# A change to a kernel

A Trainium2 kernel in raw Bass. Each change is traced through the code before it is run; then its result is given, and at the end why.

## The inputs

From the reference program:

~~~python
D_MODEL = 1024
BATCH = 1
SEQ = 512
DEPTH = 1
CHUNK = 64
N_META = 16
Q_BLOCK = 128
EPS = 1e-6
GLA_HEADS = 4
GLA_DK = 64
GLA_DV = 128
GLA_GATE_RANK = 16
GLA_TAU = 16.0
GLA_QK = GLA_HEADS * GLA_DK
GLA_VW = GLA_HEADS * GLA_DV
MLA_HEADS = 4
MLA_Q_RANK = 256
MLA_KV_RANK = 128
MLA_NOPE = 128
MLA_ROPE = 64
MLA_V = 128
MLA_OUT = MLA_HEADS * MLA_V
ROPE_BASE = 10000.0
D_MIX = GLA_VW + MLA_OUT
IN_WIDTHS = (GLA_QK, GLA_QK, GLA_VW, GLA_VW, GLA_GATE_RANK, MLA_Q_RANK, MLA_KV_RANK, MLA_ROPE)
D_IN = sum(IN_WIDTHS)
N_GROUPS = 8
EXPERTS_PER_GROUP = 8
N_EXPERTS = N_GROUPS * EXPERTS_PER_GROUP
TOP_K = 2
D_EXPERT = 512
MOE_BLOCK = 128
HG_HEADS = 8
HG_DK = 64
HG_DV = 64
HG_WIDTH = HG_HEADS * HG_DK
CONV_WIDTH = 512
CONV_K = 3
N_BRANCH = 2
PEER_HEADS = 8
PEER_NKEYS = 128
PEER_N = PEER_NKEYS * PEER_NKEYS
PEER_QDIM = 256
PEER_HALF = PEER_QDIM // 2
PEER_TOPK = 16
PEER_BLOCK = 128
IN_SPLITS = [HG_WIDTH] * 4 + [CONV_WIDTH] * 3 + [N_BRANCH * D_MODEL]
def setup_inputs(seed=0):
    out = dict(first_inputs(seed))
    for name, value in second_inputs(seed + 1).items():
        if name != "x":
            out[name + "_2"] = value
    return out
def setup_inputs(seed=0):
    import zlib
    import numpy as np
    out = dict(_drawn_inputs(seed))
    spreads = {}
    factors = {'mla_q_norm': 4.65,
     'mla_kv_norm': 3.791,
     'router_group_b': 11.61,
     'router_expert_b': 12.656,
     'hg_lb_logits_2': 4.142,
     'hg_out_norm_g_2': 12.171,
     'norm_final_g_2': 23.859,
     'gla_b_a': 3.236,
     'gla_out_norm': 6.238,
     'ffn_norm': 3.574,
     'norm_ffn_g_2': 10.805}
    for name, (base, spread) in spreads.items():
        noise = np.random.default_rng([zlib.crc32(name.encode()), seed]).standard_normal(out[name].shape)
        drawn = base * np.exp(spread * noise) if base else spread * noise
        out[name] = __import__('jax').numpy.asarray(drawn.astype(out[name].dtype))
    for name, factor in factors.items():
        out[name] = (out[name] * factor).astype(out[name].dtype)
    return out
~~~

## The kernel

This version passes the check below. Parts that the changes do not touch are left out, as marked.

~~~python
import math
from contextlib import ExitStack
import numpy as np
import concourse.bass as bass
from concourse import mybir
F32 = mybir.dt.float32
U32 = mybir.dt.uint32
I32 = mybir.dt.int32
ACT = mybir.ActivationFunctionType
ALU = mybir.AluOpType
AX = mybir.AxisListType
P = 128
D = 1024
KD = D // P
SEQ = 512
META = 16
L = META + SEQ
NT = SEQ // P
EPS = 1e-6
CHUNK = 64
MAIN = slice(META, L)
HT = SEQ // 2
FIRST, SECOND = slice(META, META + HT), slice(META + HT, L)
PIECES = (slice(0, META), MAIN)
HALVES = (slice(0, L // 2), slice(L // 2, L))
GLA_H, GLA_DK, GLA_DV, GLA_TAU, GATE_RANK = 4, 64, 128, 16.0, 16
MLA_H, NOPE, ROPE, MLA_V = 4, 128, 64, 128
# ... lines 28 to 41 left out
VEC = {}
def _vec(names):
    at = 0
    for name, width in names:
        VEC[name] = slice(at, at + width)
        at += width
    return at
VEC_W = _vec([("mix", KD), ("ffn", KD), ("final", KD), ("mix2", KD), ("ffn2", KD), ("final2", KD),
              ("qn", 2), ("kvn", 1), ("gla_out", GLA_H), ("b_a", 2), ("hg_out", KH),
              ("lb0", KH), ("lb1", KH), ("conv", 3 * KH)])
class Chain:
    def __init__(self, engine, sem):
        self.engine, self.sem, self.n = engine, sem, 0
    def __call__(self, instruction):
        self.n += 1
        instruction.then_inc(self.sem, 1)
        self.engine.wait_ge(self.sem, self.n)
class Core:
    def __init__(self, nc, stack):
        self.nc, self.stack = nc, stack
        self.psum = stack.enter_context(nc.psum_tensor("psum", [P, 8, 512], F32))
        self.sems = []
    def sem(self, name):
        self.sems.append(self.nc.alloc_semaphore(name=name))
        return self.sems[-1]
# ... lines 67 to 72 left out
    def sb(self, name, shape, dt=F32):
        return self.stack.enter_context(self.nc.sbuf_tensor("sb_" + name, shape, dt))
    def stage(self, name):
        return Stage(self, name)
class Stage:
    def __init__(self, core, name):
        self.core, self.name = core, name
    def __enter__(self):
        self.stack = ExitStack()
        return self
    def __exit__(self, *a):
        return self.stack.__exit__(*a)
    def sb(self, name, shape, dt=F32):
# ... lines 86 to 130 stand in the diff
        self.tiles = core.sb("tiles", [P, U, KD, P])
        self.rows = core.sb("rows", [P, KD, 512])
        self.ready = [core.lasting(f"tiles{u}") for u in range(U)]
        self.summed = [core.lasting(f"summed{u}") for u in range(U)]
        self.rows_ready = core.lasting("rows")
        self.turns, self.loads = 0, 0
def first_tiles(core, sp, w):
    for u in range(U):
        if core.w.turns:
            sp.wait_ge(core.w.summed[u], core.w.turns)
        sp.dma_start(core.w.tiles[:, u, 0:w[u].shape[1]], w[u]).then_inc(core.w.ready[u], 16)
def rows_ahead(core, sp, w):
    sp.dma_start(core.w.rows[:], w).then_inc(core.w.rows_ready, 16)
    core.w.loads += 1
def setup(core, A):
    nc = core.nc
    core.h = core.sb("h", [P, KD, L])
    core.y = core.sb("y", [P, KD, SEQ])
# ... lines 149 to 167 stand in the diff
              "MV4", "MV0", "MV1", "MV2", "MV3", "Q4", "Q5", "RQ0", "RQ1", "Q0", "Q1", "Q2", "Q3")
BY_VECTOR = ("MU", "NKV", "NQ", "SS0", "SS1", "SS2", "SS3", "KN0", "KN1", "KN2", "KN3", "RKD", "RKR", "RQ0", "RQ1")
def first_weights(A):
    return [A["w_in"][m] for m in FIRST_TILES]
def first_mixer(core, A, y):
    nc, ps, vec, ident = core.nc, core.psum, core.vec, core.ident
    PAIRS, NC, HALF = 2, SEQ // CHUNK, L // 2
# ... lines 175 to 181 stand in the diff
        wq, wkv = st.sb("wq", [P, 2, 6, P]), st.sb("wkv", [P, 2, 4 * P])
        cs, sn, rot = st.sb("cos", [P, L]), st.sb("sin", [P, L]), st.sb("rot", [P, P])
        krm = st.sb("krm", [ROPE, 2, P])
        kd, t1, eb, b = (st.sb(n, [P, PAIRS, L]) for n in ("kd", "t1", "eb", "b"))
# ... lines 186 to 192 left out
        stat = st.sb("stat", [P, 4, 16])
        qe, ke = zT[:, 0:2], zT[:, 2:4]
        att = core.w.rows[:, 0:4].rearrange("p i (h c) -> p i h c", c=P)
        prob = core.w.rows[:, 4:8].rearrange("p a c -> p (a c)")[:, 0:3 * L].rearrange("p (u c) -> p u c", c=L)
        q = xn[:].rearrange("p k c -> p (k c)")[:, 0:6 * SEQ].rearrange("p (m c) -> p m c", c=SEQ)
# ... lines 198 to 203 stand in the diff
         kt_ps, kt_ready, u_ps, state_ready, s_ps, s_ready, o_ps, sq_ready, inv_ready, rs_ready, silu_ready,
         sqk_ready, sqq_ready, invk, invq, rsk, rsq, kvn_ready, qn_ready, y_ready, roped) = (st.sem(n) for n in (
             "ld", "acts", "dves", "aout", "dout", "job", "gate", "logit", "lsig", "b", "e", "kd", "k",
             "ktp", "kt", "u", "st", "sp", "s", "op", "sq", "inv", "rs", "silu",
             "sqk", "sqq", "ivk", "ivq", "rsk", "rsq", "kvn", "qn", "y", "roped"))
        p_ps, mx, ex, pn, t_ps, t_out, pv_ps, pv_out = (
            st.sem(n) for n in ("psc", "mx", "ex", "pn", "tp", "to", "pvp", "pvo"))
        w_tile, w_ready, w_used, turns = core.w.tiles, core.w.ready, core.w.summed, core.w.turns
        core.w.turns += len(FIRST_TILES) // U
        at = {name: n for n, name in enumerate(FIRST_JOBS)}
# ... lines 214 to 218 left out
        def both(name):
            return ps[:, bank(name):bank(name) + 2, 0:HALF]
        def halved(t):
            return t.rearrange("p (a c) -> p a c", c=HALF)
# ... lines 223 to 238 left out
        for n, (hd, i) in enumerate(work):
# ... lines 240 to 249 left out
        def scores_at(n):
            c = first_bank[n]
            return ps[:, c:c + 2, 0:HALF] if work[n][1] == 3 else ps[:, c, 0:keys_of(n)]
        def prob_at(n):
            t = prob[:, n % 3, 0:keys_of(n)]
            return halved(t) if work[n][1] == 3 else t
# ... lines 256 to 265 stand in the diff
                        sp.dma_start(w_tile[:, n % U], w).then_inc(w_ready[n % U], 16)
# ... lines 267 to 272 stand in the diff
                    pe.wait_ge(w_ready[n % U], 16 * (turns + n // U + 1))
# ... lines 274 to 279 stand in the diff
                def values(i):
                    name = f"V{i}"
                    free_for(pe, name)
                    n, c0 = (P, META + P * i) if i < NT else (META, 0)
                    for k in range(KD):
                        last = nc.tensor.matmul(ps[0:n, bank(name)], xn[:, k, c0:c0 + n], core.w.rows[:, k],
                                                start=k == 0, stop=k == KD - 1)
                    last.then_inc(job_ps, 1)
                def decay_logits():
                    pe.wait_ge(loaded, 16 * 9)
                    pe.wait_ge(act_out, 1)
                    for p in range(PAIRS):
                        for half, c in enumerate(HALVES):
                            last = nc.tensor.matmul(ps[:, 2 * p + half, 0:HALF], wa2[ROPE:ROPE + GATE_RANK, p * P:(p + 1) * P],
# ... lines 294 to 299 stand in the diff
                        for p in range(PAIRS):
                            last = nc.tensor.transpose(ps[0:n, i // 2, (i % 2) * 256 + p * P:(i % 2) * 256 + (p + 1) * P],
                                                       kd[:, p, c0:c0 + n], ident[:])
                    last.then_inc(kt_ps, 1)
                def updates():
                    pe.wait_ge(kt_ready, 1)
                    pe.wait_ge(act_out, act_jobs.index("V3") + 1)
                    for p in range(PAIRS):
                        for j in range(1, NC):
                            side = (j - 1) % 2
                            rows = slice(CHUNK * side, CHUNK * side + CHUNK)
# ... lines 311 to 323 left out
                def gla_scores(i):
# ... lines 325 to 329 left out
                    c = slice(META + P * i, META + P * (i + 1))
                    for hd in range(GLA_H):
                        r = slice(64 * (hd % 2), 64 * (hd % 2) + 64)
# ... lines 333 to 335 left out
                def gla_out():
                    pe.wait_ge(s_ready, 2 * NT)
                    for hd in range(GLA_H):
                        r = slice(64 * (hd % 2), 64 * (hd % 2) + 64)
# ... lines 340 to 347 left out
                def gla_sums(hd):
                    free_for(pe, f"SS{hd}")
                    pe.wait_ge(sq_ready, hd + 1)
                    nc.tensor.matmul(ps[:, bank(f"SS{hd}")], core.ones[:], sq[hd], start=True, stop=True).then_inc(job_ps, 1)
                def latent_sums():
                    free_for(pe, "NKV")
                    pe.wait_ge(sqk_ready, 1)
                    for half, c in enumerate(HALVES):
                        last = nc.tensor.matmul(ps[:, bank("NKV") + half, 0:HALF], core.ones[:], sqk[:, c], start=True, stop=True)
# ... lines 357 to 362 left out
                def latent_keys(hd):
# ... lines 364 to 366 left out
                    for half, c in enumerate(HALVES):
                        last = nc.tensor.matmul(ps[:, bank(name) + half, 0:HALF], wkv[:, 0, hd * P:(hd + 1) * P], kvn[:, c],
                                                start=True, stop=True)
                    last.then_inc(job_ps, 1)
                def turned_keys(which):
                    name = ("RKD", "RKR")[which]
                    free_for(pe, name)
                    for half, c in enumerate(HALVES):
                        last = nc.tensor.matmul(ps[:, bank(name) + half, 0:HALF], krm[:, which], zT[0:ROPE, 11, c],
# ... lines 376 to 394 left out
                def scores(n):
# ... lines 396 to 403 left out
                    r = slice(64 * (hd % 2), 64 * (hd % 2) + 64)
                    qc = slice(P * i, P * (i + 1))
                    for half, c in enumerate(HALVES if i == 3 else (slice(0, keys_of(n)),)):
# ... lines 407 to 410 left out
                def turn_probabilities(n):
# ... lines 412 to 416 left out
                    for j in range(i + 1):
                        nc.tensor.transpose(ps[:, 4 + n % 2, j * P:(j + 1) * P],
                                            prob[:, n % 3, META + j * P:META + (j + 1) * P], ident[:])
                    nc.tensor.transpose(ps[0:META, 6 + n % 2, P:2 * P], prob[:, n % 3, 0:META], ident[:]).then_inc(t_ps, 1)
                def weighted(n):
                    hd, i = work[n]
                    pe.wait_ge(t_out, n + 1)
                    o = ps[:, 6 + n % 2, 0:P]
                    nc.tensor.matmul(o, mv[0:META, NT, hd * P:(hd + 1) * P], pT[0:META, n % 2, NT], start=True, stop=False)
# ... lines 426 to 431 stand in the diff
                tile(1)
                tile(2)
                tile(3)
# ... lines 435 to 474 left out
                for n in range(len(work)):
                    if n + 2 < len(work):
                        scores(n + 2)
                    turn_probabilities(n)
# ... lines 479 to 484 stand in the diff
                def tile(m):
                    arrive(act, f"T{m}")
                    act.activation(halved(zT[:, m]), both(f"T{m}"), ACT.Copy).then_inc(act_out, 1)
                def values(i):
                    n = P if i < NT else META
                    arrive(act, f"V{i}")
                    act.activation(v[0:n, i], ps[0:n, bank(f"V{i}")], ACT.Copy).then_inc(act_out, 1)
# ... lines 492 to 497 stand in the diff
                step(act.activation(t1[:], kd[:], ACT.Abs))
                step(act.activation(t1[:], t1[:], ACT.Exp, scale=-1.0))
                act.activation(t1[:], t1[:], ACT.Ln, bias=1.0).then_inc(lsig, 1)
# ... lines 501 to 504 left out
                act.activation(t1[:], t1[:], ACT.Exp, scale=1.0 / GLA_TAU).then_inc(e_ready, 1)
# ... lines 506 to 513 left out
                act.activation(sqk, zT[:, 10], ACT.Square).then_inc(sqk_ready, 1)
# ... lines 515 to 517 left out
                for k in range(2):
                    act.activation(sqq[:, k], zT[:, 8 + k, MAIN], ACT.Square).then_inc(sqq_ready, 1)
                tile(4)
                act.wait_ge(k_ready, 1)
                for hd in range(GLA_H):
                    act.wait_ge(o_ps, hd + 1)
                    act.activation(sq[hd], ps[:, hd], ACT.Square).then_inc(sq_ready, 1)
                tile(5)
                act.wait_ge(invk, 1)
                act.activation(mean_k, mean_k, ACT.Sqrt).then_inc(rsk, 1)
                act.wait_ge(invq, 1)
                act.activation(mean_q, mean_q, ACT.Sqrt).then_inc(rsq, 1)
# ... lines 530 to 536 left out
                act.activation(zT[:, 4:8, MAIN], zT[:, 4:8, MAIN], ACT.Silu).then_inc(silu_ready, 1)
# ... lines 538 to 547 left out
                def exponentials(n):
# ... lines 549 to 551 left out
                    act.activation(prob_at(n), scores_at(n), ACT.Exp, bias=stat[:, 1, n:n + 1], scale=SCALE,
                                   accum_out=stat[:, 2, n:n + 1]).then_inc(ex, 1)
# ... lines 554 to 568 left out
                    turned(n)
                    if n >= 1:
                        result(n - 1)
                result(len(work) - 1)
# ... lines 573 to 578 stand in the diff
                                      ALU.add).then_inc(logit, 1)
                dve.wait_ge(logit, PAIRS)
                step(dve.tensor_scalar(eb[:], kd[:], 0.0, None, ALU.min))
                dve.wait_ge(lsig, 1)
                step(dve.tensor_tensor(eb[:], eb[:], t1[:], ALU.subtract))
                dve.wait_ge(loaded, 16 * 9)
                for p in range(PAIRS):
                    step(dve.tensor_tensor_scan(b[:, p], reset[:], eb[:, p], 0.0, ALU.mult, ALU.add))
                step(dve.tensor_tensor(t1[:, :, 0:META], b[:, :, META - 1:META].to_broadcast([P, PAIRS, META]),
                                       b[:, :, 0:META], ALU.subtract))
                for p in range(PAIRS):
                    bm = b[:, p, MAIN].rearrange("p (n c) -> p n c", c=CHUNK)
                    step(dve.tensor_tensor(t1[:, p, MAIN].rearrange("p (n c) -> p n c", c=CHUNK),
# ... lines 592 to 595 left out
                step(dve.tensor_tensor(kd[:], ke, t1[:], ALU.mult))
# ... lines 597 to 623 left out
                def gla_mean(hd):
                    arrive(dve, f"SS{hd}")
                    dve.tensor_scalar(mean[hd], ps[:, bank(f"SS{hd}")], 1.0 / GLA_DV, EPS, ALU.mult, ALU.add).then_inc(dve_out, 1)
                    dve.wait_ge(dve_out, BY_VECTOR.index(f"SS{hd}") + 1)
                    dve.reciprocal(mean[hd], mean[hd]).then_inc(inv_ready, 1)
                arrive(dve, "NKV")
                dve.tensor_scalar(halved(mean_k), both("NKV"), 1.0 / P, EPS, ALU.mult, ALU.add).then_inc(dve_out, 1)
                dve.wait_ge(dve_out, BY_VECTOR.index("NKV") + 1)
                dve.reciprocal(mean_k, mean_k).then_inc(invk, 1)
                arrive(dve, "NQ")
                dve.tensor_scalar(mean_q, ps[:, bank("NQ")], 1.0 / (2 * P), EPS, ALU.mult, ALU.add).then_inc(dve_out, 1)
                dve.wait_ge(dve_out, BY_VECTOR.index("NQ") + 1)
                dve.reciprocal(mean_q, mean_q).then_inc(invq, 1)
                gla_mean(0)
                dve.wait_ge(rsk, 1)
                dve.scalar_tensor_tensor(out=kvn[:], in0=zT[:, 10], scalar=vec[:, VEC["kvn"]], in1=mean_k,
# ... lines 640 to 659 left out
                for hd in range(GLA_H):
                    dve.wait_ge(rs_ready, hd + 1)
# ... lines 662 to 672 left out
                def largest(n):
# ... lines 674 to 678 left out
                    dve.tensor_scalar(stat[:, 1, n:n + 1], stat[:, 0, n:n + 1], -SCALE, None, ALU.mult).then_inc(mx, 1)
                def normalize(n):
# ... lines 681 to 683 left out
                    dve.tensor_scalar(prob[:, n % 3, 0:c], prob[:, n % 3, 0:c], stat[:, 3, n:n + 1], None, ALU.mult).then_inc(pn, 1)
# ... lines 685 to 690 left out
def route(core, A, y, wr, landed, gathered, T_rows, gates, block_tok, spill):
    nc, ps, ident, h = core.nc, core.psum, core.ident, core.h
# ... lines 693 to 696 left out
    with core.stage("route") as st:
# ... lines 698 to 700 left out
        sq = st.sb("sq", [P, 2, NT, P])
        ss, total, inv, rs = st.sb("ss", [P, KD, NT]), st.sb("total", [P, NT]), st.sb("inv", [P, NT]), st.sb("rs", [P, NT])
# ... lines 703 to 716 left out
        def room(at, shape):
# ... lines 718 to 728 left out
        (loaded, gain_in, wr_ready, added, chunk_ps, logits_ps, logits_out, lg_ps, squared, folded, row_out, inv_ready,
         rs_ready, scaled, row_done, saved, own, a_in, a_out, pick_ready, count_ps, rank_ps, hot_ready, table_ps, cleared,
         table_ready) = (st.sem(n) for n in (
             "ld", "gi", "wr", "added", "chunk", "lgps", "lgout", "lg", "sq", "fold", "ro", "inv",
             "rs", "scaled", "rd", "sv", "own", "ai", "ao", "pk", "cps", "rk", "hot", "tps", "cl", "table"))
        w_tile, w_ready, w_used, turns = core.w.tiles, core.w.ready, core.w.summed, core.w.turns
# ... lines 735 to 738 left out
        with nc.Block() as block:
            @block.sync
            def _(sp):
                for dst, src in ((router, "w_router"), (bias, "b_router"), (tri, "before"), (io, "iota128"), (tok, "places")):
                    sp.dma_start(dst[:], A[src]).then_inc(loaded, 16)
                for m in range(U, KD):
                    sp.wait_ge(w_used[m % U], turns + m // U)
                    sp.dma_start(w_tile[:, m % U], A["w_out"][m]).then_inc(w_ready[m % U], 16)
                for n in range(MOE_RING):
                    sp.dma_start(wr[:, n], source[n % 6 // 2][2 * (n // 6) + n % 2]).then_inc(landed[n], 16)
                sp.wait_ge(w_used[3], turns + 2)
                sp.dma_start(gain_row, A["ffn_rows"]).then_inc(gain_in, 16)
                for i in range(NT):
                    sp.wait_ge(row_done, i + 1)
                    sp.dma_start(T_rows[i * P:(i + 1) * P], rows[:, i]).then_inc(saved, 16)
                sp.wait_ge(saved, 16 * NT)
            @block.tensor
            def _(pe):
                def result(m):
                    pe.wait_ge(w_ready[m % U], 16 * (turns + m // U + 1))
# ... lines 759 to 801 left out
            def _(act):
                for m in range(KD):
# ... lines 804 to 806 left out
                    act.activation(sq[:, m % 2], ps[:, 2 + m % 2].rearrange("p (i c) -> p i c", c=P), ACT.Square).then_inc(squared, 1)
# ... lines 808 to 812 left out
                act.wait_ge(inv_ready, 1)
                act.activation(rs[:], inv[:], ACT.Sqrt).then_inc(rs_ready, 1)
                act.wait_ge(rs_ready, 1)
                act.wait_ge(row_out, KD)
                for i in range(NT):
                    act.activation(rows[:, i], rows[:, i], ACT.Copy, scale=rs[:, i:i + 1]).then_inc(scaled, 1)
# ... lines 819 to 822 left out
            def _(dve):
                step = Chain(dve, own)
                gain = core.vec[:, VEC["ffn"]]
                dve.wait_ge(loaded, 80)
                dve.tensor_tensor(router[:], router[:], gain.unsqueeze(2).to_broadcast([P, KD, NR]), ALU.mult).then_inc(wr_ready, 1)
                def fold(m):
                    dve.wait_ge(squared, m + 1)
                    dve.tensor_reduce(ss[:, m], sq[:, m % 2], AX.X, ALU.add).then_inc(folded, 1)
# ... lines 831 to 841 left out
                dve.sem_inc(inv_ready, 1)
                dve.wait_ge(rs_ready, 1)
# ... lines 844 to 847 left out
                for i in range(NT):
                    dve.max(g8[:, i], lg[:, i, 0:8]).then_inc(own, 1)
                step.n += NT
                dve.wait_ge(own, step.n)
                for i in range(NT):
                    dve.max_index(gi[:, i], g8[:, i], lg[:, i, 0:8]).then_inc(own, 1)
                step.n += NT
                dve.wait_ge(own, step.n)
# ... lines 856 to 858 left out
                for i in range(NT):
                    dve.tensor_tensor(prod[:, i], lg[:, i, 8:].rearrange("p (g e) -> p e g", g=N_GROUPS),
                                      hot[:, i].unsqueeze(1).to_broadcast([P, PER_GROUP, N_GROUPS]), ALU.mult).then_inc(own, 1)
                step.n += NT
                dve.wait_ge(own, step.n)
                step(dve.tensor_reduce(el[:], prod, AX.X, ALU.add))
                for i in range(NT):
                    dve.max(e8[:, i], el[:, i]).then_inc(own, 1)
                step.n += NT
                dve.wait_ge(own, step.n)
                for i in range(NT):
                    dve.max_index(ei[:, i], e8[:, i], el[:, i]).then_inc(own, 1)
                step.n += NT
                dve.wait_ge(own, step.n)
# ... lines 873 to 933 left out
            def _(pool):
                for u in range(2):
                    pool.wait_ge(w_used[u], turns + 2)
                    pool.memset(xg[:, u], 0.0).then_inc(cleared, 1)
                pool.wait_ge(gain_in, 16)
                for i in range(NT):
                    pool.wait_ge(scaled, i + 1)
                    pool.tensor_tensor(rows[:, i], rows[:, i], gain_row, ALU.mult).then_inc(row_done, 1)
                pool.wait_ge(table_ready, 1)
                pool.wait_ge(saved, 16 * NT)
                for q in range(2):
                    pool.wait_ge(cleared, q + 1)
                    pool.indirect_dma_start(out=xg[:, q], out_offset=None, in_=T_rows,
                                            in_offset=bass.IndirectOffsetOnAxis(ap=block_tok[:, q, 0:1], axis=0),
                                            bounds_check=SEQ - 1, oob_is_err=False).then_inc(gathered[q], 16)
# ... lines 949 to 951 left out
def experts(core, A, wr, landed, gathered, work, T_rows, Y_rows, block_tok, spill):
    nc, ps, ident = core.nc, core.psum, core.ident
    F, RING, PAIRS = D_EXPERT, MOE_RING, N_EXPERTS // 2
# ... lines 955 to 958 left out
    with core.stage("moe") as st:
        idx = st.sb("idx", [S2, 2], U32)
        xg = core.w.tiles[:, 0:2].rearrange("p u k c -> p u (k c)")
        xT = work[:, 0:4].rearrange("p (u a) (k s) -> p u (a k) s", u=2, s=S2)
# ... lines 963 to 965 left out
        stored = [st.sem(f"ys{u}") for u in range(2)]
        used = [st.sem(n) for n in ("gate", "up", "down")]
        (turned, x_ready, sg_ready, hd_ready, h_turned, h_ready, yo_ready, idx_ready, gate_pool,
         gate_pe) = (st.sem(n) for n in ("xps", "xT", "sg", "hd", "hps", "hT", "yo", "idx",
# ... lines 970 to 1016 left out
        def tokens_out(dve, u, n, seen):
            dve.wait_ge(turned, n + 1)
            dve.wait_ge(used[UP], seen)
            dve.tensor_copy(xT[:, u], ps[:, 0:2].rearrange("p b (k s) -> p (b k) s", s=S2)).then_inc(x_ready, 1)
# ... lines 1021 to 1032 left out
        with nc.Block() as block:
            @block.sync
            def _(sp):
                for n in range(RING, uses):
                    sp.wait_ge(used[(n - RING) % 6 // 2], (n - RING) // 6 + 1)
                    sp.dma_start(wr[:, n % RING], source[n % 6 // 2][2 * (n // 6) + n % 2]).then_inc(landed[n % RING], 16)
            @block.gpsimd
            def _(pool):
                def take(q):
                    pool.indirect_dma_start(out=xg[:, q % 2], out_offset=None, in_=T_rows,
                                            in_offset=bass.IndirectOffsetOnAxis(ap=block_tok[:, q, 0:1], axis=0),
                                            bounds_check=SEQ - 1, oob_is_err=False).then_inc(gathered[q % 2], 16)
                for q in range(PAIRS):
                    if q + 2 < PAIRS:
                        pool.wait_ge(turned, q + 1)
                        take(q + 2)
                    pool.wait_ge(yo_ready, 2 * q + 2)
                    pool.indirect_dma_start(out=Y_rows, out_offset=bass.IndirectOffsetOnAxis(ap=block_tok[:, q, 1:2], axis=0),
                                            in_=yo[:, q % 2], in_offset=None,
                                            bounds_check=2 * SEQ - 1, oob_is_err=False).then_inc(stored[q % 2], 16)
                for u in range(2):
                    pool.wait_ge(stored[u], 16 * (PAIRS // 2))
            @block.tensor
            def _(pe):
                turn_tokens(pe, 0, 0, 16)
                for q in range(PAIRS):
                    pe.wait_ge(x_ready, q + 1)
                    pe.wait_ge(hd_ready, q)
                    into(pe, GATE, 2, q % 2, slots_of(q, GATE), waits_of(q, GATE))
                    into(pe, UP, 3, q % 2, slots_of(q, UP), waits_of(q, UP))
                    if q + 1 < PAIRS:
                        turn_tokens(pe, (q + 1) % 2, q + 1, 16 * ((q + 1) // 2 + 1))
                    turn_hidden(pe, q)
                    down(pe, q, slots_of(q, DOWN), waits_of(q, DOWN))
            @block.vector
            def _(dve):
                tokens_out(dve, 0, 0, 0)
                for q in range(PAIRS):
                    hidden(dve, q)
                    if q + 1 < PAIRS:
                        tokens_out(dve, (q + 1) % 2, q + 1, q)
                    hidden_out(dve, q)
            @block.scalar
            def _(act):
                for q in range(PAIRS):
                    activate(act, q)
                    result_out(act, q % 2, q, 16 * (q // 2))
# ... lines 1080 to 1086 left out
        with nc.Block() as block:
            @block.sync
            def _(sp):
                def body(b):
                    for half in range(2):
                        e = sp.value_load(spill[0:1, slice_of(b * 2 + half)], min_val=0, max_val=N_EXPERTS - 1)
                        for kind in range(3):
                            sp.wait_ge(used[kind], b + PAIRS)
                            sp.dma_start(wr[:, 2 * kind + half], source[kind][e]).then_inc(landed[2 * kind + half], 16)
                spilled(sp, body)
            @block.gpsimd
            def _(pool):
                def body(b):
                    pool.wait_ge(turned, b + PAIRS)
                    pool.tensor_copy(idx[:], block_tok[:, slice_of(b + PAIRS)].rearrange("p b o -> p (b o)")).then_inc(idx_ready, 1)
                    pool.wait_ge(idx_ready, b + 1)
                    pool.sem_inc(gate_pool, 1)
                    pool.indirect_dma_start(out=xg[:, 0], out_offset=None, in_=T_rows,
                                            in_offset=bass.IndirectOffsetOnAxis(ap=idx[:, 0:1], axis=0),
                                            bounds_check=SEQ - 1, oob_is_err=False).then_inc(gathered[0], 16)
                    pool.wait_ge(yo_ready, b * 2 + (2 * PAIRS + 2))
                    pool.sem_inc(gate_pool, 1)
                    pool.indirect_dma_start(out=Y_rows, out_offset=bass.IndirectOffsetOnAxis(ap=idx[:, 1:2], axis=0),
                                            in_=yo[:, 0], in_offset=None,
                                            bounds_check=2 * SEQ - 1, oob_is_err=False).then_inc(stored[0], 16)
                    pool.wait_ge(stored[0], (b + PAIRS // 2 + 1) * 16)
                    pool.sem_inc(gate_pool, 1)
                spilled(pool, body)
            @block.tensor
            def _(pe):
                def body(b):
                    waits = [(b + EACH + 1) * 16] * 2
                    turn_tokens(pe, 0, b + PAIRS, (b + PAIRS // 2 + 1) * 16)
                    pe.wait_ge(x_ready, b + PAIRS + 1)
                    pe.wait_ge(hd_ready, b + PAIRS)
                    into(pe, GATE, 2, 0, (0, 1), waits)
                    into(pe, UP, 3, 0, (2, 3), waits)
                    turn_hidden(pe, b + PAIRS)
                    down(pe, b + PAIRS, (4, 5), waits)
                spilled(pe, body)
            @block.vector
            def _(dve):
                def body(b):
                    tokens_out(dve, 0, b + PAIRS, b + PAIRS)
                    hidden(dve, b + PAIRS)
                    hidden_out(dve, b + PAIRS)
                spilled(dve, body)
            @block.scalar
            def _(act):
                def body(b):
                    activate(act, b + PAIRS)
                    result_out(act, 0, b + PAIRS, (b + PAIRS // 2) * 16)
                spilled(act, body)
def slice_of(n):
    return bass.ds(n, 1)
def combine(core, A, Y_rows, gates):
    nc, ps, ident, vec, h, xn = core.nc, core.psum, core.ident, core.vec, core.h, core.y
    HALF_TOKENS = SEQ // 2
    final, mix2 = vec[:, VEC["final"]], vec[:, VEC["mix2"]]
    with core.stage("comb") as st:
        g = st.sb("g", [P, 2, NT, D])
        sq = st.sb("sq", [P, KD, SEQ])
# ... lines 1149 to 1151 left out
        own = st.sem("own")
        got = [st.sem(f"got{n}") for n in range(NT)]
        (mixed, t_ps, added, squared, gains_ready, summed, inv3, root3, inv4, root4) = (
            st.sem(n) for n in ("mixed", "tps", "added", "sq", "gains", "sum", "inv3", "root3", "inv4", "root4"))
# ... lines 1156 to 1159 left out
        with nc.Block() as block:
            @block.sync
            def _(sp):
                placed = Y_rows.rearrange("(j i p) d -> i p j d", j=2, p=P)
                for i in range(NT):
                    sp.dma_start(g[:, :, i], placed[i]).then_inc(got[i], 16)
                first_tiles(core, sp, second_weights(A))
                rows_ahead(core, sp, A["w_v2"])
            @block.tensor
            def _(pe):
                for i in range(NT):
                    pe.wait_ge(mixed, i + 1)
                    for k in range(KD):
                        last = nc.tensor.transpose(ps[:, 2 * i + k // 4, (k % 4) * P:(k % 4 + 1) * P],
                                                   g[:, 0, i, k * P:(k + 1) * P], ident[:])
                    last.then_inc(t_ps, 1)
                pe.wait_ge(gains_ready, 1)
                for n in range(2):
                    pe.wait_ge(squared, 2 * n + 2)
                    for k in range(KD):
                        nc.tensor.matmul(ps[:, 2 * n, 0:HALF_TOKENS], core.ones[:], sq[:, k, half(n)], start=k == 0, stop=k == KD - 1)
                        last = nc.tensor.matmul(ps[:, 2 * n + 1, 0:HALF_TOKENS], square[:, k], sq[:, k, half(n)],
                                                start=k == 0, stop=k == KD - 1)
                    last.then_inc(summed, 1)
            @block.scalar
            def _(act):
                for i in range(NT):
                    act.wait_ge(added, i + 1)
                    act.activation(sq[:, :, i * P:(i + 1) * P], tile(h, i), ACT.Square).then_inc(squared, 1)
                for n in range(2):
                    act.wait_ge(inv3, n + 1)
                    act.activation(r3[:, half(n)], m3[:, half(n)], ACT.Sqrt).then_inc(root3, 1)
                    act.wait_ge(inv4, n + 1)
                    act.activation(r4[:, half(n)], m4[:, half(n)], ACT.Sqrt).then_inc(root4, 1)
            @block.vector
            def _(dve):
# ... lines 1196 to 1239 left out
def first_block(core, A):
# ... lines 1241 to 1243 left out
    with core.stage("ffn1") as st:
# ... lines 1245 to 1248 left out
        with core.stage("ffn1w") as s2:
            wr = s2.sb("w", [P, MOE_RING, KD * D_EXPERT])
            landed = [s2.sem(f"landed{n}") for n in range(MOE_RING)]
            gathered = [s2.sem(f"gathered{u}") for u in range(2)]
# ... lines 1253 to 1261 left out
def second_mixer(core, A, ya1, yb1):
    nc, ps, vec, ident = core.nc, core.psum, core.vec, core.ident
    NC, NL = SEQ // CHUNK, len(LEVELS) + 1
    with core.stage("mix2") as st:
        xn = core.y
# ... lines 1267 to 1286 left out
        (loaded, dves, pools, lb_in, lb_out, sig, forget, logf, b_ready, e_ready, k_ready, q_act, v_ps, copied, g_act,
         kt_ps, kt_out, u_ps, state_ready, cleared, d_ready, f_ready, ql, kl, s_ps, s_out, o_ps, sq_ready, ss_ps,
         mean_out, inv_ready, rs_ready, silu_g, y_ready, conv_done, sig_a, sig_b, merged, added, next_sq, next_ss, next_inv,
         next_root) = (st.sem(n) for n in (
# ... lines 1291 to 1294 left out
        w_tile, w_ready, w_used, turns = core.w.tiles, core.w.ready, core.w.summed, core.w.turns
        core.w.turns += LOADS_2 // U
        FQG, CONV, GA, GB, BR, OUT = 0, 12, 24, 32, 40, 48
# ... lines 1298 to 1301 left out
        with nc.Block() as block:
            @block.sync
            def _(sp):
                for dst, src in ((reset, "reset_main"), (mask, "level_masks"), (heads, "head_pairs")):
                    sp.dma_start(dst[:], A[src]).then_inc(loaded, 16)
                for n, w in enumerate(second_weights(A)):
                    if n >= U:
                        sp.wait_ge(w_used[n % U], turns + n // U)
                        sp.dma_start(w_tile[:, n % U], w).then_inc(w_ready[n % U], 16)
                first_tiles(core, sp, A["w_query"])
            @block.tensor
            def _(pe):
                def product(n):
                    pe.wait_ge(w_ready[n % U], 16 * (turns + n // U + 1))
                    turn = bank_turn(n)
                    width = SEQ if n < GA else HT
# ... lines 1318 to 1380 left out
                def sums(p):
                    if p == 0:
                        pe.wait_ge(loaded, 48)
                    pe.wait_ge(sq_ready, p + 1)
# ... lines 1385 to 1387 left out
                def branches(m):
                    n = BR + m
                    pe.wait_ge(w_ready[n % U], 16 * (turns + n // U + 1))
# ... lines 1391 to 1400 left out
                def result(m):
                    n = OUT + m
                    pe.wait_ge(w_ready[n % U], 16 * (turns + n // U + 1))
# ... lines 1404 to 1447 left out
            def _(act):
# ... lines 1449 to 1490 left out
                for p in range(KH):
                    act.wait_ge(o_ps, p + 1)
                    act.activation(K[:, 0, p], ps[:, p], ACT.Square).then_inc(sq_ready, 1)
# ... lines 1494 to 1501 left out
                for p in range(KH):
                    act.wait_ge(inv_ready, p + 1)
                    act.activation(K[:, 0, p], F[:, 0, p], ACT.Sqrt).then_inc(rs_ready, 1)
# ... lines 1505 to 1514 left out
                for m in range(KD):
                    act.wait_ge(added, m + 1)
                    act.activation(sqn[:, m], core.h[:, m, FIRST], ACT.Square).then_inc(next_sq, 1)
                act.wait_ge(next_inv, 1)
                act.activation(next_rs, next_mean, ACT.Sqrt).then_inc(next_root, 1)
            @block.gpsimd
            def _(pool):
# ... lines 1522 to 1548 left out
            def _(dve):
# ... lines 1550 to 1566 left out
                dve.wait_ge(loaded, 48)
# ... lines 1568 to 1627 left out
                for p in range(KH):
                    dve.wait_ge(ss_ps, p + 1)
                    dve.tensor_scalar(K[:, 1, p], ps[:, 4 + p % 2], 1.0 / HG_D, EPS, ALU.mult, ALU.add).then_inc(mean_out, 1)
                    dve.wait_ge(mean_out, p + 1)
                    dve.reciprocal(F[:, 0, p], K[:, 1, p]).then_inc(inv_ready, 1)
                for p in range(KH):
                    dve.wait_ge(rs_ready, p + 1)
# ... lines 1635 to 1659 left out
GA, GB, BR, OUT = (KD * n for n in range(4))
# ... lines 1661 to 1684 left out
def peer(core, A, ya1, yb1, out):
    nc, ps, ident, h = core.nc, core.psum, core.ident, core.h
    hn = core.y
    xn = core.y[:, :, HT:]
    H, K = PEER_H, TOPK
    LOW = -3.0e38
    PICKS, BATCH, GROUPS = H * K, 2, 2 * NT * PEER_H // 2
    BATCHES, PER = NT * PICKS // BATCH, K // BATCH
    DIAGS = 4
    with core.stage("peer") as st:
# ... lines 1695 to 1711 left out
        acts, mix = st.sb("acts", [P, DIAGS, BATCH]), st.sb("mix", [P, DIAGS, BATCH])
        diag = st.sb("diag", [P, DIAGS, BATCH, P])
        stat = st.sb("stat", [P, NT, 4])
        hr = core.w.rows[:].rearrange("p (i b) c -> p i (b c)", b=2)
        gain = core.w.tiles[:, 0].rearrange("p k c -> p (k c)")
# ... lines 1717 to 1719 left out
        mean, rs = ya1[:, 0], ya1[:, 1]
        place_of = {job: n for n, job in enumerate(TILES_ORDER)}
        BANK = (0, 2, 6, 0)
        (loaded, own, q_out, s_ps, s_out, r_ps, r_out, picked, e_in, e_out, dotted, gelued, mixed, diagonal, spent,
         squared, meaned, rooted, done, saved, gain_in, gated, sig_a, sig_b, merged, added, late_sq, late_ss, late_inv,
         late_root, hn_ready) = (
            st.sem(n) for n in ("ld", "own", "qo", "sp", "so", "rp", "ro", "pick", "ei", "eo", "dot", "gelu", "mix",
                                "diag", "spent", "sq", "mean", "root", "done", "saved", "gain", "gated", "sga", "sgb", "merged", "added", "lsq", "lss", "linv",
            "lroot", "hn"))
        landed = [st.sem(f"row{n}") for n in range(RING)]
        w_ready, w_used, turns = core.w.ready, core.w.summed, core.w.turns
# ... lines 1731 to 1737 left out
        with nc.Block() as block:
            @block.sync
            def _(sp):
                sp.dma_start(keys[:], A["keys"]).then_inc(loaded, 16)
                sp.dma_start(io[:], A["iota16"]).then_inc(loaded, 16)
                for n, (name, m) in enumerate(TILES_ORDER):
                    if n >= U:
                        sp.wait_ge(w_used[n % U], turns + n // U)
                        sp.dma_start(core.w.tiles[:, n % U], late_weights(A, name, m)).then_inc(w_ready[n % U], 16)
                sp.wait_ge(w_used[0], turns + len(TILES_ORDER) // U)
                sp.dma_start(gain, A["final2_rows"]).then_inc(gain_in, 16)
                for i in range(NT):
                    sp.wait_ge(done, i + 1)
                    sp.dma_start(out[i], res).then_inc(saved, 16)
                sp.wait_ge(saved, 16 * NT)
            @block.gpsimd
            def _(pool):
                for n in range(NT * PICKS):
                    g, slot = n // K, n % RING
                    i, j = tile_of(g), head_of(g) * K + n % K
                    if n % K == 0:
                        pool.wait_ge(picked, g + 1)
                    if n >= RING:
                        pool.wait_ge(spent, n - RING + 1)
                    pool.indirect_dma_start(out=ring[:, slot], out_offset=None, in_=A["peer_uv"],
                                            in_offset=bass.IndirectOffsetOnAxis(ap=pick[:, i, j:j + 1], axis=0)
                                            ).then_inc(landed[slot], 16)
            @block.tensor
            def _(pe):
                def arrive(name, m):
                    n = place_of[name, m]
                    pe.wait_ge(w_ready[n % U], 16 * (turns + n // U + 1))
# ... lines 1770 to 1781 left out
                def scores(r):
                    if r == 0:
                        pe.wait_ge(loaded, 32)
# ... lines 1785 to 1886 left out
            def _(act):
# ... lines 1888 to 1906 left out
                def late_square(m):
                    act.wait_ge(added, m + 1)
                    act.activation(sqn[:, m], h[:, m, SECOND], ACT.Square).then_inc(late_sq, 1)
# ... lines 1910 to 1922 left out
                def diagonals(b):
# ... lines 1924 to 1926 left out
                    for x in range(BATCH):
                        act.activation(diag[:, b % DIAGS, x], ident[:], ACT.Copy, scale=mix[:, b % DIAGS, x:x + 1]).then_inc(diagonal, 1)
                def squares(i):
# ... lines 1930 to 1935 left out
                    act.activation(res.rearrange("p (b c) -> p b c", b=2),
                                   ps[:, BANK[i]:BANK[i] + 2], ACT.Square, accum_out=stat[:, i, 0:1]).then_inc(squared, 1)
# ... lines 1938 to 1978 left out
            def _(dve):
# ... lines 1980 to 2101 left out
        core = Core(nc, stack)
        core.w = Weights(core)
# ... lines 2104 to 2118 left out
def constants():
# ... lines 2120 to 2127 left out
    inv = (np.float32(10000.0) ** (-np.arange(0, ROPE, 2, dtype=np.float32) / np.float32(ROPE))).astype(np.float32)
# ... lines 2129 to 2132 left out
    half = ROPE // 2
# ... lines 2134 to 2206 left out
~~~

## The check

Each version is built for the chip and then run in the instruction-level simulator with its race detector on. The run must end, and the outputs must be finite and agree with the reference within bounds. A version can fail by a data race, a semaphore race, a deadlock, NaN or inf, wrong values, a read of memory that it has not written, or a refusal by the build. The simulator fills memory that was never written with NaN and refuses most reads of bytes that still belong to an earlier tile. The race detector takes semaphore waits and drains, with what follows from them, as order. Queue order serves between TensorE's matmuls and transposes, except in the row-tile case below; on another engine it does not order a compute instruction's write after an earlier compute instruction's read, whatever the distance. It also counts as data races, when nothing orders them, two engines on one PSUM bank and 32-partition quadrant, reads included; two matmuls from different row tiles of one tiling mode into one bank and quadrant; and two Pool instructions in which different Q7 cores both read or both write the same 16 partitions, the cores being counted from each operand's start partition. A wait on an engine's compute instruction covers its earlier compute instructions. Most reads of SBUF or PSUM bytes last written under another tensor's name are refused, padding included.

## Change 1, to the kernel above

~~~diff
--- before.py
+++ after.py
@@ -86,45 +86,6 @@
         return self.stack.enter_context(self.core.nc.sbuf_tensor(f"{self.name}_{name}", shape, dt))
     def sem(self, name):
         return self.core.sem(f"{self.name}_{name}")
-def norm(core, name, src, dst, gain, dim, pieces=(slice(0, SEQ),), room=None):
-    nc, ps = core.nc, core.psum
-    nk = src.shape[1]
-    width = src.shape[2]
-    with core.stage(name) as st:
-        if room is None:
-            sq = st.sb("sq", [P, nk, width])
-            mean, inv, rs = (st.sb(n, [P, width]) for n in ("mean", "inv", "rs"))
-        else:
-            sq, (mean, inv, rs) = room
-        sq_ready, ss_ready = st.sem("sq"), st.sem("ss")
-        inv_ready, rs_ready, own = st.sem("inv"), st.sem("rs"), st.sem("own")
-        with nc.Block() as block:
-            @block.scalar
-            def _(act):
-                for k in range(nk):
-                    act.activation(sq[:, k], src[:, k], ACT.Square).then_inc(sq_ready, 1)
-                act.wait_ge(inv_ready, 1)
-                act.activation(rs[:], inv[:], ACT.Sqrt).then_inc(rs_ready, 1)
-            @block.tensor
-            def _(pe):
-                for k in range(nk):
-                    pe.wait_ge(sq_ready, k + 1)
-                    for b, c in enumerate(pieces):
-                        last = nc.tensor.matmul(ps[:, b, 0:c.stop - c.start], core.ones[:], sq[:, k, c],
-                                                start=k == 0, stop=k == nk - 1)
-                last.then_inc(ss_ready, 1)
-            @block.vector
-            def _(dve):
-                step = Chain(dve, own)
-                dve.wait_ge(ss_ready, 1)
-                for b, c in enumerate(pieces):
-                    step(dve.tensor_scalar(mean[:, c], ps[:, b, 0:c.stop - c.start], 1.0 / dim, EPS,
-                                           ALU.mult, ALU.add))
-                dve.reciprocal(inv[:], mean[:]).then_inc(inv_ready, 1)
-                dve.wait_ge(rs_ready, 1)
-                for k in range(nk):
-                    dve.scalar_tensor_tensor(out=dst[:, k], in0=src[:, k], scalar=gain[:, k:k + 1],
-                                             in1=rs[:], op0=ALU.mult, op1=ALU.mult)
 U = 4
 class Weights:
     def __init__(self, core):
@@ -149,19 +110,6 @@
     core.ones = core.sb("ones", [P, P])
     core.ident = core.sb("ident", [P, P])
     core.vec = core.sb("vec", [P, VEC_W])
-    loaded = core.sem("setup_loaded")
-    with nc.Block() as block:
-        @block.sync
-        def _(sp):
-            sp.dma_start(core.h[:], A["xT"]).then_inc(loaded, 16)
-            first_tiles(core, sp, first_weights(A))
-            sp.dma_start(core.vec[:], A["vectors"]).then_inc(loaded, 16)
-            sp.dma_start(core.ident[:], A["ident"]).then_inc(loaded, 16)
-            rows_ahead(core, sp, A["w_v"])
-            sp.wait_ge(loaded, 48)
-        @block.gpsimd
-        def _(pool):
-            pool.memset(core.ones[:], 1.0)
 FIRST_TILES = (11, 0, 1, 2, 3, 10, 8, 9, 4, 5, 6, 7)
 FIRST_JOBS = ("T11", "T0", "T1", "T2", "T3", "V4", "V0", "V1", "V2", "V3", "MU", "T10", "T8", "T9", "T4", "T5",
               "NKV", "NQ", "SS0", "T6", "SS1", "SS2", "T7", "SS3", "KN0", "KN1", "KN2", "KN3", "RKD", "RKR",
@@ -175,7 +123,6 @@
     SCALE = float(NOPE + ROPE) ** -0.5
     with core.stage("mix1") as st:
         xn = st.sb("xn", [P, KD, L])
-        norm(core, "n1", core.h, xn, vec[:, VEC["mix"]], D, HALVES)
         zT = st.sb("zT", [P, 12, L])
         v = st.sb("v", [P, NT + 1, 512])
         wa2, reset, mask = st.sb("wa2", [P, 2 * P]), st.sb("reset", [P, L]), st.sb("mask", [P, P])
@@ -198,6 +145,10 @@
         sqq = mv[:, 0:2]
         sqk = mv[:, 2:4].rearrange("p a c -> p (a c)")[:, 0:L]
         mean_k, mean_q = rt[:, 0], rt[:, 1, 0:SEQ]
+        n_sq, n_mean, n_inv, n_rs = zT[:, 0:KD], b[:, 0], b[:, 1], t1[:, 0]
+        h, h_in = core.h, [st.sem(f"h{n}") for n in range(KD // 2)]
+        ones_set, vec_in, ident_in, n_squared, n_summed, n_inverse, n_root, xn_ready = (
+            st.sem(n) for n in ("ones", "vec", "ident", "nsq", "nsum", "ninv", "nroot", "xn"))
         sq = [t1[:, 0, 0:SEQ], t1[:, 1, 0:SEQ], b[:, 0, 0:SEQ], b[:, 1, 0:SEQ]]
         mean = [kd[:, 0, 0:SEQ], kd[:, 1, 0:SEQ], eb[:, 0, 0:SEQ], eb[:, 1, 0:SEQ]]
         (loaded, acts, dves, act_out, dve_out, job_ps, gate_ps, logit, lsig, b_ready, e_ready, kd_ready, k_ready,
@@ -256,10 +207,17 @@
         with nc.Block() as block:
             @block.sync
             def _(sp):
+                sp.dma_start(core.vec[:], A["vectors"]).then_inc(vec_in, 16)
+                for n in range(KD // 2):
+                    sp.dma_start(h[:, 2 * n:2 * n + 2], A["xT"][:, 2 * n:2 * n + 2]).then_inc(h_in[n], 16)
+                for u in range(U):
+                    sp.dma_start(w_tile[:, u], first_weights(A)[u]).then_inc(w_ready[u], 16)
                 sp.dma_start(wa2[ROPE:ROPE + GATE_RANK], A["w_a2"]).then_inc(loaded, 16)
                 for dst, src in ((reset, "reset"), (mask, "chunk_causal"), (wq, "w_qb"), (wkv, "w_kvb"), (cs, "rope_cos"),
                                  (sn, "rope_sin"), (rot, "rope_rot"), (krm, "rope_pair")):
                     sp.dma_start(dst[:], A[src]).then_inc(loaded, 16)
+                sp.dma_start(ident[:], A["ident"]).then_inc(ident_in, 16)
+                rows_ahead(core, sp, A["w_v"])
                 for n, w in enumerate(first_weights(A)):
                     if n >= U:
                         sp.wait_ge(w_used[n % U], turns + n // U)
@@ -267,6 +225,14 @@
                 first_tiles(core, sp, A["w_out"])
             @block.tensor
             def _(pe):
+                def squares_summed():
+                    pe.wait_ge(ones_set, 1)
+                    for k in range(KD):
+                        pe.wait_ge(n_squared, k + 1)
+                        for half, c in enumerate(HALVES):
+                            last = nc.tensor.matmul(ps[:, half, 0:HALF], core.ones[:], n_sq[:, k, c], start=k == 0, stop=k == KD - 1)
+                            if k == KD - 1:
+                                last.then_inc(n_summed, 1)
                 def tile(m):
                     name = f"T{m}"
                     n = ring_jobs.index(name)
@@ -274,6 +240,8 @@
                     free_for(pe, name)
                     for half, c in enumerate(HALVES):
                         for k in range(KD):
+                            if n == 0:
+                                pe.wait_ge(xn_ready, half * KD + k + 1)
                             last = nc.tensor.matmul(ps[:, bank(name) + half, 0:HALF], w_tile[:, n % U, k], xn[:, k, c],
                                                     start=k == 0, stop=k == KD - 1)
                     last.then_inc(w_used[n % U], 1)
@@ -294,6 +262,7 @@
                                                     zT[ROPE:ROPE + GATE_RANK, 11, c], start=True, stop=True)
                     last.then_inc(gate_ps, 1)
                 def turn_keys():
+                    pe.wait_ge(ident_in, 16)
                     pe.wait_ge(kd_ready, 1)
                     for i in range(NT + 1):
                         n, c0 = (P, META + P * i) if i < NT else (META, 0)
@@ -426,6 +395,7 @@
                     for j in range(i + 1):
                         last = nc.tensor.matmul(o, mv[:, j, hd * P:(hd + 1) * P], pT[:, n % 2, j], start=False, stop=j == i)
                     last.then_inc(pv_ps, 1)
+                squares_summed()
                 tile(11)
                 tile(0)
                 decay_logits()
@@ -479,6 +449,9 @@
                     if n >= 1:
                         weighted(n - 1)
                 weighted(len(work) - 1)
+            @block.gpsimd
+            def _(pool):
+                pool.memset(core.ones[:], 1.0).then_inc(ones_set, 1)
             @block.scalar
             def _(act):
                 step = Chain(act, acts)
@@ -492,6 +465,14 @@
                 def root(hd):
                     act.wait_ge(inv_ready, hd + 1)
                     act.activation(mean[hd], mean[hd], ACT.Sqrt).then_inc(rs_ready, 1)
+                act.wait_ge(ones_set, 1)
+                act.activation(stat[:, 0, 0:1], core.ones[:, 0:1], ACT.Square)
+                for k in range(KD):
+                    act.wait_ge(h_in[k // 2], 16)
+                    act.activation(n_sq[:, k], h[:, k], ACT.Square).then_inc(n_squared, 1)
+                for half, c in enumerate(HALVES):
+                    act.wait_ge(n_inverse, half + 1)
+                    act.activation(n_rs[:, c], n_inv[:, c], ACT.Sqrt).then_inc(n_root, 1)
                 tile(11)
                 tile(0)
                 act.wait_ge(logit, PAIRS)
@@ -573,6 +554,19 @@
             @block.vector
             def _(dve):
                 step = Chain(dve, dves)
+                for half, c in enumerate(HALVES):
+                    dve.wait_ge(n_summed, half + 1)
+                    step(dve.tensor_scalar(n_mean[:, c], ps[:, half, 0:HALF], 1.0 / D, EPS, ALU.mult, ALU.add))
+                    dve.reciprocal(n_inv[:, c], n_mean[:, c]).then_inc(n_inverse, 1)
+                dve.wait_ge(vec_in, 16)
+                for n in range(KD // 2):
+                    dve.wait_ge(h_in[n], 16)
+                for half, c in enumerate(HALVES):
+                    dve.wait_ge(n_root, half + 1)
+                    for k in range(KD):
+                        dve.scalar_tensor_tensor(out=xn[:, k, c], in0=h[:, k, c], scalar=vec[:, VEC["mix"]][:, k:k + 1],
+                                                 in1=n_rs[:, c], op0=ALU.mult, op1=ALU.mult).then_inc(xn_ready, 1)
+                dve.wait_ge(xn_ready, 2 * KD)
                 dve.wait_ge(gate_ps, 1)
                 for p in range(PAIRS):
                     dve.tensor_scalar(halved(kd[:, p]), ps[:, 2 * p:2 * p + 2, 0:HALF], vec[:, VEC["b_a"]][:, p:p + 1], None,
~~~

### Trace

1. The hunks in order.
- `norm` removed: its stage buffers `sq`, `mean`, `inv`, `rs`, five semaphores and its block go.
- `setup`: the block with the loads of h, vec, ident, the first tiles and rows, and the `ones` memset, goes, with `sp.wait_ge(loaded, 48)`.
- `first_mixer`: the `norm` call goes. New views are `n_sq = zT[:, 0:8]`, `n_mean = b[:, 0]`, `n_inv = b[:, 1]`, `n_rs = t1[:, 0]`. New semaphores are `h_in` (4) and eight others.
- Sync: vec, four pieces of h, four weight tiles, ident, and `rows_ahead`.
- TensorE: `squares_summed` on banks 0 and 1, `xn_ready` waits in `tile`, `ident_in` wait in `turn_keys`.
- Pool: memset of `core.ones`.
- ScalarE: one Square into `stat[:, 0, 0:1]`, eight squares, two square roots.
- VectorE: mean and reciprocal per half, then sixteen products into xn.

2. The removed waits. The 48 covered h, vec and ident, and the block's end covered `ones`. Now h goes by `h_in[n]` at 16, vec by `vec_in`, ident by `ident_in`, ones by `ones_set`. The readers of h are ScalarE (`act.wait_ge(h_in[k // 2], 16)`, k=0,1 on piece 0, k=7 on piece 3) and VectorE, which waits for all four. Each piece has its own semaphore, so no partial counts mix; the Trainium skill's DMA page says only the full 16 means the data landed. Each DMA moves `h[:, 2n:2n+2]`, and four of them cover k=0..7 at 528 columns.

3. Could vec be read early? Its printed VectorE readers follow `dve.wait_ge(vec_in, 16)`. A ScalarE reader after `act.wait_ge(logit, PAIRS)` is also covered, since `logit` is raised after that wait. Before it ScalarE only runs squares, roots and tiles 11 and 0. The first printed transpose with ident follows `pe.wait_ge(ident_in, 16)`, and the later ones are on the same queue.

4. Weights and counts. `turns` is read as 0, then `core.w.turns` becomes 3. Would `first_tiles` here have waited on 3 and hung? The inlined loop has no wait: `sp.dma_start(w_tile[:, u], ...)` raises `w_ready[u]` to 16. Tile 11 has n=0 and needs 16*(0+0+1)=16. For n=4 the sync engine waits for `w_used[0]` at 1, and for n=11 `w_used[3]` at 2. The closing `first_tiles` waits for 3 on each, and three uses per slot give it. No cycle: nothing in the sync queue before n=4 waits.

5. `loaded` in the mixer: wa2 is one DMA and the tuple holds eight (reset, mask, wq, wkv, cs, sn, rot, krm), so nine, equal to `16 * 9`. Ident comes after them and raises another semaphore.

6. `rows_ahead` raises `rows_ready` by 16 and makes `loads` 1 while the sync body is traced. The TensorE wait for it is left out; the old setup did not wait for rows either, so a wait must stand in the mixer. Whether its number is read before the sync body cannot be seen. Rows itself has no earlier accessor in the kernel as printed.

7. `squares_summed`. For k=0 it waits for `n_squared` 1, then writes banks 0 and 1 with start. The middle trip k=4 waits for 5 and accumulates. At k=7 the half-0 matmul raises `n_summed` to 1 and half 1 raises it to 2. VectorE reads bank 0 at 1 while TensorE may still write bank 1. Is that a collision? The two banks differ, and the PSUM page of the Trainium skill puts the conflict per bank and quadrant. Each bank holds one group of 264 columns, within 512. `core.ones` is covered by `ones_set`.

8. Next writers of banks 0 and 1. `free_for(pe, "T11")` knows nothing of VectorE's new reads. Before the first matmul of tile 11, however, stands `pe.wait_ge(xn_ready, half * KD + k + 1)` with value 1. The first increment comes from a product issued after both mean steps, each of which waits on `dves`. Both reads are therefore over whatever bank T11 has, and the same holds for `decay_logits` on banks 0 to 3.

9. The `xn_ready` numbers: the products run half, then k. Half 0 gives 1..8 and half 1 gives 9..16. The tile waits for 1..8 on half 0 and 9..16 on half 1, in matching order. The branch needs `n == 0`; `ring_jobs` is left out, but T11 heads both printed orders. Tile 0 and the value jobs come after 16 on the same queue. One engine raises it in order.

10. VectorE and ScalarE exchange. Half 0: the mean is written, `step` waits, the reciprocal raises `n_inverse` to 1, the root raises `n_root` to 1. Half 1 then uses columns 264..527, so ScalarE's read of `n_inv` half 0 and VectorE's write of half 1 are disjoint. VectorE reads `n_rs[:, c]` only after `n_root` of that half. The bare reciprocal has no own wait, but no VectorE instruction reads `n_inv`. Two more counts on `dves` shift only the Chain's own numbers in the printed lines.

11. Reuse of aliases.
- zT[:, 0:8]: ScalarE overwrites zT[:, 0] in `tile(0)` after TensorE's reads; ScalarE had waited on `n_inverse` 2, which follows `n_summed` 2, the last of those matmuls.
- t1: Abs writes it after `logit` 2. VectorE's reads of `n_rs` end before `dve.wait_ge(xn_ready, 2 * KD)`, which precedes the `logit` increments.
- b: the scans write it. ScalarE's reads of `n_inv` ended at `n_root` 2, and VectorE's reads of `n_mean` ended before `n_inverse` 2, which the roots waited for.
- xn is later reused as q, as before, behind these.

12. The odd Square into `stat[:, 0, 0:1]` has no increment. Its input is guarded by `ones_set`. The later VectorE write of column 0 in `largest` follows scores that depend on much later ScalarE instructions; a wait on those covers this one. Nothing between reads its value.

13. Uninitialised or foreign bytes: n_sq, n_mean, n_inv and n_rs are written in full before their reads, under the names of zT, b and t1. xn gets all of 8×528. The `ones` memset is on Pool into SBUF, which is legal. The products have one PSUM-free operand set, all starting at partition 0, so no quadrant mismatch arises.

14. Space and names. The removed norm buffers were released before zT was allocated, and no buffer is added. Semaphores rise by 12 against 6 removed; their total cannot be formed from the printed lines. A semaphore named `xn` beside a buffer `xn` matches the existing pair `kd`. No other call of `norm` is printed.

15. Weighing. No printed path leads to a race, a hang or unwritten bytes. The riskiest new access is TensorE's next write, in `decay_logits`, over banks VectorE has just read, closed by `pe.wait_ge(xn_ready, half * KD + k + 1)`. What remains is the unseen number of the rows wait and any unseen semaphore total. The forecast is a pass.

Verdict before the run: it passes the check (chance of passing: 88 in 100).

### Result

The version passed the check. It also gave the right result on a Trainium2 chip.

## Why change 1 passed

A near version deadlocked:

~~~text
DeadlockException: Deadlock detected!
simulate(): machine quiescent with 20 timeline(s) still parked — deadlock:
  core 0 I-1135: parked on SemWait { wait: SyncWait { sync_type: semaphore, id: 127, ant_name: Some("mix1_gate"), wait_mode: sem_ge_imm, wait_value: Some(1), wait_reg: None }, receive_overhead_ns: 7 }
  core 0 I-128: parked on SemWait { wait: SyncWait { sync_type: semaphore, id: 100, ant_name: Some("lasting_tiles0"), wait_mode: sem_ge_imm, wait_value: Some(16), wait_reg: None }, receive_overhead_ns: 12 }
[cut]
~~~

From that version to this one:

~~~diff
--- before.py
+++ after.py
@@ -211,5 +211,6 @@
                 for n in range(KD // 2):
                     sp.dma_start(h[:, 2 * n:2 * n + 2], A["xT"][:, 2 * n:2 * n + 2]).then_inc(h_in[n], 16)
-                first_tiles(core, sp, first_weights(A))
+                for u in range(U):
+                    sp.dma_start(w_tile[:, u], first_weights(A)[u]).then_inc(w_ready[u], 16)
                 sp.dma_start(wa2[ROPE:ROPE + GATE_RANK], A["w_a2"]).then_inc(loaded, 16)
                 for dst, src in ((reset, "reset"), (mask, "chunk_causal"), (wq, "w_qb"), (wkv, "w_kvb"), (cs, "rope_cos"),
~~~

The place that could most easily have broken is the move of the first weight loads out of `setup`. `first_tiles` decides at build time: `if core.w.turns:` it emits `sp.wait_ge(core.w.summed[u], core.w.turns)`. In `setup` the count was still 0, so no wait was emitted. In `first_mixer` the line `core.w.turns += len(FIRST_TILES) // U` stands before the block and makes it 12 // 4 = 3.

A call there puts a wait for `summed[0]` at 3 before the first weight load. Only TensorE raises that semaphore, at the end of each tile, and tile 11 needs `w_ready[0]` at 16 first. That is a cycle.

The near version's message shows it: I-128 is parked on `lasting_tiles0` at 16, likely TensorE before tile 11, and I-1135 on `mix1_gate` at 1, likely VectorE at `dve.wait_ge(gate_ps, 1)`. The sync engine's own wait is not in the uncut part.

The passing lines, `for u in range(U):` with `sp.dma_start(w_tile[:, u], first_weights(A)[u]).then_inc(w_ready[u], 16)`, load the same tiles with the same increments and no wait. The slots have no earlier user, so none is needed. The deciding rule comes from the code: a wait on a count that only later work can reach never ends.

The trace in hindsight. The forecast was right. Step 4 decided it: it asked whether `first_tiles` would have waited on 3 and hung, and closed that on the inlined loop, which the near version's message confirms. Recounted: 12 tiles over 4 slots give 3 turns, and one plus eight loads give 9 for `16 * 9`. The twelve new semaphores stand against six removed. Step 6 left the number of the rows wait open, step 9 used the unprinted `ring_jobs`, and step 12 supposed that a later wait covers the extra Square. The pass shows no failure from these in the check.

To carry over. When a helper that emits waits from a build-time counter is moved or called from a new place, read the counter's value at that call and check that the awaited count can be reached before the helper's own loads land.
